# A change to a kernel

A Trainium2 kernel in Tile. Each change is traced through the code before it is run; then its result is given, and at the end why.

## The inputs

From the reference program:

~~~python
D_MODEL = 1024
BATCH = 1
SEQ = 1024
DEPTH = 1
SB_HEADS = 4
SB_HD = 128
SB_W = SB_HEADS * SB_HD
SB_BLOCK = 128
GDN_HEADS = 4
GDN_HD = 128
GDN_W = GDN_HEADS * GDN_HD
GDN_CONV = 4
GDN_CHUNK = 64
GLA_HEADS = 4
GLA_KD = 128
GLA_VD = 256
GLA_KW = GLA_HEADS * GLA_KD
GLA_VW = GLA_HEADS * GLA_VD
GLA_RANK = 16
GLA_TAU = 16.0
GLA_CHUNK = 64
N_BRANCH = 3
RMS_EPS = 1e-6
L2_EPS = 1e-6
IN_SPLITS = (SB_W, SB_W, SB_W, SB_W,
             GDN_W, GDN_W, GDN_W, GDN_W, GDN_HEADS, GDN_HEADS,
             GLA_KW, GLA_KW, GLA_VW, GLA_VW, GLA_RANK,
             N_BRANCH * D_MODEL)
N_IN = sum(IN_SPLITS)
kernel_name = "hybrid_sb_gdn_gla_adaln"
_drawn_inputs = setup_inputs
def setup_inputs(seed: int = 0) -> dict:
    key = jax.random.key(seed)
    ks = jax.random.split(key, 24)
    L, D = DEPTH, D_MODEL
    nrm = lambda k, shape, s: jax.random.normal(k, shape, jnp.float32) * s
    dt = jnp.exp(jax.random.uniform(ks[10], (L, GDN_HEADS), jnp.float32,
                                    minval=math.log(1e-3), maxval=math.log(1e-1)))
    return {
        "x": nrm(ks[0], (BATCH, SEQ, D), 1.0),
        "c": nrm(ks[1], (BATCH, D), 1.0),
        "ada_w": nrm(ks[2], (L, D, 3 * D), 0.5 * D ** -0.5),
        "ada_b": nrm(ks[3], (L, 3 * D), 0.02),
        "norm_g": 1.0 + nrm(ks[4], (L, D), 0.02),
        "w_in": nrm(ks[5], (L, D, N_IN), D ** -0.5),
        "sb_qnorm": 1.0 + nrm(ks[6], (L, SB_HD), 0.02),
        "sb_knorm": 1.0 + nrm(ks[7], (L, SB_HD), 0.02),
        "gdn_conv": nrm(ks[8], (L, GDN_CONV, 3 * GDN_W), GDN_CONV ** -0.5),
        "gdn_a_log": jnp.log(jax.random.uniform(ks[9], (L, GDN_HEADS), jnp.float32,
                                                minval=1.0, maxval=16.0)),
        "gdn_dt_bias": dt + jnp.log(-jnp.expm1(-dt)),
        "gdn_onorm": 1.0 + nrm(ks[11], (L, GDN_HD), 0.02),
        "gla_w2": nrm(ks[12], (L, GLA_RANK, GLA_KW), GLA_RANK ** -0.5),
        "gla_b": nrm(ks[13], (L, GLA_KW), 0.1),
        "gla_onorm": 1.0 + nrm(ks[14], (L, GLA_VD), 0.02),
        "merge_b": nrm(ks[15], (L, N_BRANCH * D), 0.1),
        "proj_sb": nrm(ks[16], (L, SB_W, D), SB_W ** -0.5),
        "proj_gdn": nrm(ks[17], (L, GDN_W, D), GDN_W ** -0.5),
        "proj_gla": nrm(ks[18], (L, GLA_VW, D), GLA_VW ** -0.5),
        "w_out": nrm(ks[19], (L, D, D), D ** -0.5),
    }
def setup_inputs(seed=0):
    import zlib
    import numpy as np
    out = dict(_drawn_inputs(seed))
    spreads = {}
    factors = {'ada_b': 3.805,
     'norm_g': 8.0,
     'sb_qnorm': 8.0,
     'sb_knorm': 8.0,
     'gdn_a_log': 3.799,
     'gdn_onorm': 8.0,
     'gla_b': 8.0,
     'gla_onorm': 8.0,
     'merge_b': 8.0}
    for name, (base, spread) in spreads.items():
        noise = np.random.default_rng([zlib.crc32(name.encode()), seed]).standard_normal(out[name].shape)
        drawn = base * np.exp(spread * noise) if base else spread * noise
        out[name] = __import__('jax').numpy.asarray(drawn.astype(out[name].dtype))
    for name, factor in factors.items():
        out[name] = (out[name] * factor).astype(out[name].dtype)
    return out
~~~

## The kernel

This version passes the check below. Parts that the changes do not touch are left out, as marked.

~~~python
import math
from contextlib import ExitStack
import numpy as np
import concourse.bass as bass
import concourse.bacc as bacc
import concourse.tile as tile
from concourse import mybir
from concourse._compat import with_exitstack
from concourse.bass_utils import run_bass_kernel_spmd
F32 = mybir.dt.float32
F32R = mybir.dt.float32r
BF16 = mybir.dt.bfloat16
AF = mybir.ActivationFunctionType
ALU = mybir.AluOpType
AX = mybir.AxisListType
P = 128
D = 1024
T = 1024
KT = D // P
HALF = 512
NH = 4
RANK = 16
CH = T // P
NEG = -1.0e30
EPS = 1e-6
EARLY = [(g, d) for g in (1, 0, 2) for d in range(KT)]
FILL = (5, 1, 4, 0, 0, 0, 0, 0, 0, 4)
PLAIN = (2, 2)
O_SQ, O_SK, O_SV, O_SZ = 0, 512, 1024, 1536
O_DQ, O_DK, O_DV, O_DZ = 2048, 2560, 3072, 3584
O_DB, O_DA = 4096, 4100
O_LQ, O_LK, O_LV, O_LZ, O_LR = 4104, 4616, 5128, 6152, 7176
O_MG = 7192
COLS = {}
for _name, _n in (("norm_g", 8), ("ada_b", 24), ("sb_qnorm", 1), ("sb_knorm", 1), ("conv", 48),
                  ("gdn_onorm", 1), ("gla_b", 4), ("gla_onorm", 2), ("merge_b", 24),
                  ("a_log", 1), ("dt_bias", 1)):
    COLS[_name] = sum(v[1] for v in COLS.values()), _n
NCOL = sum(v[1] for v in COLS.values())
CONST = {}
for _name, _n in (("ident", 128), ("strict", 128), ("inclT", 128), ("glam", 192), ("gdnm", 32), ("par", 2), ("blk", 4)):
    CONST[_name] = sum(v[1] for v in CONST.values()), _n
NCONST = sum(v[1] for v in CONST.values())
@with_exitstack
def kernel_body(ctx: ExitStack, tc: tile.TileContext, xT: bass.AP, c: bass.AP,
                             adaT: bass.AP, w_in: bass.AP, cols: bass.AP, consts: bass.AP,
                             gla_w2: bass.AP, proj_sb: bass.AP, proj_gdn: bass.AP,
                             proj_gla: bass.AP, w_out: bass.AP, outT: bass.AP):
    nc = tc.nc
    cp = ctx.enter_context(tc.tile_pool(name="cp", bufs=1))
    hp = ctx.enter_context(tc.tile_pool(name="hp", bufs=16))
    wp = ctx.enter_context(tc.tile_pool(name="wp", bufs=6))
    mp = ctx.enter_context(tc.tile_pool(name="mp", bufs=2))
    sp = ctx.enter_context(tc.tile_pool(name="sp", bufs=2))
    pa = ctx.enter_context(tc.tile_pool(name="pa", bufs=2, space=bass.MemoryType.PSUM))
    pl = ctx.enter_context(tc.tile_pool(name="pl", bufs=3, space=bass.MemoryType.PSUM))
    pt = ctx.enter_context(tc.tile_pool(name="pt", bufs=1, space=bass.MemoryType.PSUM))
    pm = ctx.enter_context(tc.tile_pool(name="pm", bufs=2, space=bass.MemoryType.PSUM))
    dp = ctx.enter_context(tc.tile_pool(name="dp", bufs=1, space=bass.MemoryType.DRAM))
    ctx.enter_context(tc.manual_schedule(engines={mybir.EngineType.PE}))
    ONE_MID = ("w0", "w2", "w3", "w4", "w5", "w7", "v5")
    def big(tag, w=1024, dt=F32):
        return mp.tile([P, w], dt, tag=tag, name=tag, bufs=3 if tag == "u5" else 2)
    def mid(tag, w=512, dt=F32):
        return sp.tile([P, w], dt, tag=tag, name=tag, bufs=1 if tag in ONE_MID else 3 if tag in ("c0", "c8", "c9") else 2)
    def bank(pool, tag, *shape):
        return pool.tile([P, *shape], F32, tag=tag, name=tag)
    clock = [0.0]
    tr_held = [0.0]
    def tr_free():
        while tr_held[0] > clock[0]:
            yield tr_held[0] - clock[0]
    def tr_hold(ns):
        tr_held[0] = clock[0] + ns
    def mm(out, lhsT, rhs, cost, **kw):
        clock[0] += cost
        return nc.tensor.matmul(out, lhsT=lhsT, rhs=rhs, **kw)
    col = cp.tile([P, NCOL], F32, name="col")
# ... lines 79 to 86 left out
    cst = cp.tile([P, NCONST], F32, name="cst")
    nc.scalar.dma_start(out=cst, in_=consts)
    def K(name):
        o, n = CONST[name]
        return cst[:, o:o + n]
    def C(name, i=0, n=1):
        o = COLS[name][0] + i
        return col[:, o:o + n]
    ident = K("ident")
    def pe_t(out, in_):
        clock[0] += 109
        k = in_.shape[0]
        nc.tensor.transpose(out=out, in_=in_, identity=ident[:k, :k])
    identb = cp.tile([P, P], BF16, name="identb")
    nc.vector.tensor_copy(out=identb, in_=ident)
    strictb = cp.tile([P, P], BF16, name="strictb")
    nc.vector.tensor_copy(out=strictb, in_=K("strict"))
    ones = cp.tile([P, P], F32, name="ones")
    nc.vector.memset(ones, 1.0)
    one_c = ones[:, 0:1]
    eps_c = cp.tile([P, 1], F32, name="eps_c")
    nc.vector.memset(eps_c, EPS)
    mhalf = cp.tile([P, 16], F32, name="mhalf")
    nc.vector.memset(mhalf, -0.5)
    zero_c = cp.tile([P, 1], F32, name="zero_c")
    nc.vector.memset(zero_c, 0.0)
    DA = slice(64, 64 + NH)
    DB = slice(32, 32 + NH)
    na = cp.tile([P, 1], F32, name="na")
    nc.scalar.activation(out=na[DA, :], in_=C("a_log")[DA, :], func=AF.Exp)
    c_row = big("u8")
    for hf in range(2):
        sl = slice(hf * HALF, (hf + 1) * HALF)
        ps = bank(pm, "mx", HALF)
        mm(ps, ones[0:1, :], crow[0:1, sl], 858, start=True, stop=True)
        nc.scalar.activation(out=c_row[:, sl], in_=ps, func=AF.Silu)
    def split(hi, lo, raw, scale=None):
        if scale is None:
            nc.scalar.copy(out=hi, in_=raw)
            nc.vector.tensor_sub(out=lo, in0=raw, in1=hi.bitcast(F32))
        else:
            nc.scalar.activation(out=hi, in_=raw, func=AF.Copy, scale=scale)
            nc.vector.scalar_tensor_tensor(out=lo, in0=raw, scalar=scale, in1=hi.bitcast(F32),
                                           op0=ALU.mult, op1=ALU.subtract)
    def raw_tile():
        return wp.tile([P, 4, P], F32, tag="raw", name="raw", bufs=8)
    def w_tile():
        return wp.tile([P, 2, 4, P], F32R, tag="w", name="w")
    def load_raw(src, k0):
        raw = raw_tile()
        nc.sync.dma_start(out=raw, in_=src[k0 * P:(k0 + 4) * P, :].rearrange("(k p) n -> p k n", p=P))
        return raw
    def load_half(hi, lo, src, k0):
        split(hi, lo, load_raw(src, k0))
    def load_w(src, kt=KT):
        ws = []
        for k0 in range(0, kt, 4):
            w = w_tile()
            load_half(w[:, 0], w[:, 1], src, k0)
            ws.append(w)
        return ws
    def load_tm(offs):
        whi, wlo = ([w_tile().rearrange("p a k n -> p (a k n)").rearrange("p (k n) -> p k n", k=4)
                     for _ in range(2)] for _ in range(2))
        for i, o in enumerate(offs):
            cs = slice(i * P, (i + 1) * P)
            for j in range(2):
                load_half(whi[j][:, :, cs], wlo[j][:, :, cs], w_in[:, o:o + P], 4 * j)
        return whi, wlo
    h_hi, h_lo = [], []
    def run_cm(w, evac, rhs=None, kt=KT, soon=None):
        r_hi, r_lo = rhs or (h_hi, h_lo)
        late = getattr(evac, "late", None)
        for hf in range(2):
            sl = slice(hf * HALF, (hf + 1) * HALF)
            ps = bank(pa, "acc", HALF)
            n = 0
            for k in range(kt):
                for a, r in ((0, r_hi), (0, r_lo), (1, r_hi)):
                    mm(ps, w[k // 4][:, a, k % 4, :], r[k][:, sl], 216, start=(n == 0),
                       stop=(n == 3 * kt - 1))
                    n += 1
                    if n == 18 and hf == 0 and late is not None:
                        late()
                    if n % 6 == 0 and n < 3 * kt:
                        yield
            evac(hf, sl, ps)
            if hf == 0 and soon is not None:
                for _ in range(3):
                    soon()
            yield
    def run_tm(w, evac):
        whi, wlo = w
        late = getattr(evac, "late", None)
        for t2 in range(CH // 2):
            ps = bank(pa, "acc", HALF)
            for j in range(2):
                ts = slice((2 * t2 + j) * P, (2 * t2 + j + 1) * P)
                n = 0
                for k in range(KT):
                    for r, b in ((h_hi, whi), (h_hi, wlo), (h_lo, whi)):
                        mm(ps[:, j * 256:(j + 1) * 256], r[k][:, ts], b[k // 4][:, k % 4, :], 109,
                           start=(n == 0), stop=(n == 3 * KT - 1))
                        n += 1
                        if n == 12 and j == 1 and late is not None:
# ... lines 192 to 196 left out
    def cm_in(o, evac):
        return (lambda: load_w(w_in[:, o:o + P])), (lambda w: run_cm(w, evac()))
    def tm_in(offs, evac):
        return (lambda: load_tm(offs)), (lambda w: run_tm(w, evac()))
    done = {}
    def dense(units):
        groups = [(g, name, reqs) for name, gs in units for g, reqs in gs]
        loaded = [groups[0][0][0]()]
        for i, ((_, run), name, reqs) in enumerate(groups):
            if i + 1 < len(groups):
                loaded.append(groups[i + 1][0][0]())
            while not all(r in done for r in reqs):
                yield "blocked"
            yield from run(loaded[i])
            loaded[i] = None
            if i + 1 == len(groups) or groups[i + 1][1] != name:
                done[name] = clock[0]
    def emit(tasks, filler):
        live, waiting = [], list(tasks)
        while live or waiting:
            for t in list(waiting):
                name, gen, reqs, lag = t
                if all(r in done for r in reqs):
                    ready = max([done[r] for r in reqs] + [0.0]) + lag
                    live.append([ready, len(tasks) - len(waiting), name, gen()])
                    waiting.remove(t)
            live.sort(key=lambda e: e[:2])
            if not live or live[0][0] > clock[0]:
                got = next(filler, "end")
                if got not in ("blocked", "end"):
                    continue
                assert live, [t[0] for t in waiting]
                clock[0] = max(clock[0], live[0][0])
            e = live[0]
            wait = next(e[3], None)
            if wait is None:
                live.remove(e)
                done[e[2]] = clock[0]
# ... lines 235 to 238 left out
    def copy_to(dst, **kw):
        def f(hf, sl, ps):
            if kw:
                nc.scalar.activation(out=dst[:, sl], in_=ps, func=AF.Copy, **kw)
            else:
                nc.scalar.copy(out=dst[:, sl], in_=ps)
        return f
    def rstd_cols(out, ss, n, inv):
        nc.vector.tensor_scalar(out=out, in0=ss, scalar1=inv, scalar2=EPS,
                                op0=ALU.mult, op1=ALU.add)
        nc.gpsimd.tensor_tensor(out=out, in0=out, in1=mhalf[:, 0:n], op=ALU.pow)
    def v3(ap, c=4):
        return ap.rearrange("p (c t) -> p c t", c=c)
    def colb(ap, n, w):
        return ap.unsqueeze(2).broadcast_to([P, n, w])
    mod = cp.tile([P, 24], F32, name="mod")
    def conditioning(j, t_w="u6", t_p="u3"):
        aw = big(t_w)
        nc.sync.dma_start(out=aw, in_=adaT[j * P:(j + 1) * P, :])
        junk = big(t_p)
        nc.vector.tensor_tensor_reduce(out=junk, in0=aw, in1=c_row, scale=1.0, scalar=0.0,
                                       op0=ALU.mult, op1=ALU.add, accum_out=mod[:, j:j + 1])
        nc.vector.tensor_add(out=mod[:, j:j + 1], in0=mod[:, j:j + 1], in1=C("ada_b", j))
    warm = cp.tile([P, 1], F32, name="warm")
# ... lines 263 to 285 left out
    amp = cp.tile([P, KT], F32, name="amp")
# ... lines 287 to 290 left out
    for k in range(KT):
        conditioning(k)
        conditioning(8 + k)
        raw = raw_tile()
# ... lines 295 to 304 left out
        hi = hp.tile([P, T], F32R, tag="h", name="h_hi")
        lo = hp.tile([P, T], F32R, tag="h", name="h_lo")
# ... lines 307 to 334 left out
    def conv_silu(r, i, h):
        t = big(f"u{1 + i}")
        j = 4 * (4 * i + h)
        nc.vector.tensor_scalar(out=t, in0=r[:, 0:T], scalar1=C("conv", j), scalar2=None,
                                op0=ALU.mult)
        for tap in range(1, 4):
            nc.vector.scalar_tensor_tensor(out=t, in0=r[:, tap:tap + T],
                                           scalar=C("conv", j + tap), in1=t,
                                           op0=ALU.mult, op1=ALU.add)
        return t
    def silu(*ts):
        for t in ts:
            nc.scalar.activation(out=t, in_=t, func=AF.Silu)
# ... lines 348 to 352 left out
            def fz(hf, sl, ps):
                cz(hf, sl, ps)
                if hf == 1:
                    silu(*st["qkv"], z)
# ... lines 357 to 360 left out
        def f(hf, sl, ps):
            cp_(hf, sl, ps)
            if hf == 1:
                st["qkv"][i] = conv_silu(r, i, h)
        return f
    def gdn_groups(st):
        h = st["h"]
        reqs = [[f"G.{kind}{h - 2}.1"] if h >= 2 else [] for kind in "vvss"]
        return [(cm_in(o + h * P, lambda i=i: gdn_evac(st, i)), r)
                for (i, o), r in zip(((0, O_DQ), (2, O_DV), (1, O_DK), (3, O_DZ)), reqs)]
    G = [{"h": h, "qkv": [None] * 3} for h in range(NH)]
# ... lines 372 to 378 left out
    raw = big("u7").rearrange("p (k n) -> p k n", k=KT)
# ... lines 380 to 385 left out
    lr_d = dp.tile([3 * RANK, T], F32, name="lr_d")
    w2_d = dp.tile([3 * RANK, HALF], F32, name="w2_d")
# ... lines 388 to 393 left out
    gam_d = dp.tile([NH, T], F32, name="gam_d")
# ... lines 395 to 397 left out
    def small_evac(hf, sl, ps):
        raw = mid("v0")
        nc.scalar.copy(out=raw[0:96, :], in_=ps[0:96, :])
        nc.gpsimd.tensor_copy(out=rows[DB, sl], in_=raw[DB, :])
        nc.gpsimd.tensor_scalar(out=gt[0][DA, sl], in0=raw[DA, :], scalar1=C("dt_bias")[DA, :],
                                scalar2=None, op0=ALU.add)
        parts = [mid("v3", dt=F32R)[0:RANK, :] for _ in range(2)]
        split(*parts, raw[0:RANK, :])
        for i, n in enumerate((0, 1, 0)):
            nc.sync.dma_start(out=lr_d[i * RANK:(i + 1) * RANK, sl], in_=parts[n].bitcast(F32))
# ... lines 408 to 422 left out
    beta_c = cp.tile([P, CH, NH], F32, name="beta_c")
    gam_c = cp.tile([P, CH, NH], F32, name="gam_c")
    gneg_c = cp.tile([P, CH, NH], F32, name="gneg_c")
    ncoef_c = cp.tile([P, CH, NH], F32, name="ncoef_c")
# ... lines 427 to 441 left out
    g_dram = {e: dp.tile([P, T], F32, name=f"g_dram{e[0]}_{e[1]}") for e in EARLY}
    y_dram = [dp.tile([P, T], F32, name=f"y_dram{i}") for i in range(16)]
    def gdn_prep(st, q):
# ... lines 445 to 451 left out
        A = st["A"][:, hs]
# ... lines 453 to 497 left out
        ad = dp.tile([4, 8 * 2064], F32, tag="ad", name="ad", bufs=2)
        nc.sync.dma_start(out=ad[:, 0:P * P].rearrange("c (i t) -> i c t", t=P), in_=A3)
        L = mid("w0", 256)
# ... lines 501 to 520 left out
        for src in (Xl, Zl):
            xd = dp.tile([32, 256], F32, tag="xd", name="xd", bufs=4)
            nc.sync.dma_start(out=xd, in_=src[0:32, :])
            m["lanes"].append(xd)
    def gdn_inv(st, q):
# ... lines 526 to 528 left out
        A = st["A"][:, hs]
        A3 = v3(A)
        XZ = mid("w2", 256)
# ... lines 532 to 548 left out
        def blocks(ps, lhsT, rhs):
            for ch in range(4):
                for b in range(4):
                    bs = slice(32 * b, 32 * b + 32)
                    ts = slice(32 * ch, 32 * ch + 32)
                    mm(ps[bs, ts], lhsT[bs, ts], rhs[bs, ts], 34, start=True, stop=True,
                       tile_position=(32 * b, 32 * b))
        w_ps = bank(pl, "lv", P)
        blocks(w_ps, As, Zc)
        W = mid("w4", P)
        nc.scalar.copy(out=W, in_=w_ps)
# ... lines 560 to 565 left out
        QK, Z = qz[:, 0:HALF], qz[:, HALF:]
# ... lines 567 to 580 left out
        W = mid("w4", P)
# ... lines 582 to 610 left out
        nc.scalar.copy(out=W2[0:64, :], in_=w_ps[0:64, :])
# ... lines 612 to 619 left out
    def gdn_vq(st, q):
# ... lines 621 to 625 left out
        QK = m["QK"]
# ... lines 627 to 666 left out
    def gdn_scan(st, q):
# ... lines 668 to 671 left out
        S = st.get("S")
        o_ps = bank(pm, "mx", 4, P)
        for i in range(4):
            ts = slice(i * P, (i + 1) * P)
            ch = 4 * q + i
            if S is None:
                R = Vb[:, ts]
            else:
                s_ps = bank(pm, "mx", P)
                mm(s_ps, kT[:, ts], S, 218, start=True, stop=True)
                R = mid("r0", P)
# ... lines 683 to 702 left out
            S = st.get("S")
# ... lines 704 to 711 left out
        ps = bank(pt, "tr", 4, P)
# ... lines 713 to 715 left out
        sl = slice(q * HALF, (q + 1) * HALF)
# ... lines 717 to 734 left out
    def gla_groups(st):
        h = st["h"]
        def q_evac():
            st["q"] = big("u1")
            return copy_to(st["q"], scale=P ** -0.5)
        def k_evac():
            st["k"] = big("u2")
            return copy_to(st["k"])
        def z_evac(e):
            z = big(f"u{3 + e}")
            st["z"].append(z)
            cz = copy_to(z)
            def f(hf, sl, ps):
                cz(hf, sl, ps)
                if e == hf == 1:
                    silu(*st["z"])
            return f
        def v_evac():
            st["v"] = [(big(t, dt=F32R), big(t, dt=F32R)) for t in ("u7", "u8")]
            def f(t2, ps):
                o = (t2 % 2) * HALF
                split(*(t[:, o:o + HALF] for t in st["v"][t2 // 2]), ps)
            return f
# ... lines 758 to 770 left out
        sl = slice(q * HALF, (q + 1) * HALF)
# ... lines 772 to 780 left out
        ps = bank(pt, "tr", HALF)
# ... lines 782 to 794 left out
    def gla_prep(st, q):
        h = st["h"]
        sl = slice(q * HALF, (q + 1) * HALF)
# ... lines 798 to 800 left out
        def small(li, lhs, rhs):
            for i in range(4):
                for b in range(4):
                    t0 = i * P + 32 * b
                    mm(lvl[i // 2][32 * b:32 * b + 32, i % 2, li, :], lhs[:, t0:t0 + 32],
                       rhs[:, t0:t0 + 32], 34, start=True, stop=True,
                       tile_position=(0, 32 * b))
# ... lines 808 to 811 left out
        for li, s in enumerate((64, 32, 16, 8, 4, 2, 1)):
            def v4(ap):
                return ap.rearrange("p (g two u) -> p g two u", two=2, u=s)
            f = mid("v1")
# ... lines 816 to 881 left out
        nc.scalar.copy(out=a3[0:64, :, 64:128], in_=off[0:64, :, 64:128])
        nc.scalar.copy(out=a3[0:32, :, 32:64], in_=off[0:32, :, 32:64])
        nc.scalar.copy(out=a3[64:96, :, 96:128], in_=off[64:96, :, 96:128])
# ... lines 885 to 889 left out
        ps = bank(pt, "tr", 4, P)
# ... lines 891 to 894 left out
    def gla_scan(st, q):
        h = st["h"]
        qe, kdT, att, egl = st[q]
        outs = []
        def mm3(out, lhsT, rhs, start=True, stop=True):
            for n, (a, b) in enumerate(((0, 0), (0, 1), (1, 0))):
                mm(out, lhsT[a], rhs[b], 109, start=start and n == 0, stop=stop and n == 2)
        for i in range(4):
# ... lines 903 to 908 left out
            S = st.get("S")
# ... lines 910 to 947 left out
    def sb_groups(st):
        h = st["h"]
        def v_evac():
            sb_v[h // 2] = [big("u7"), big("u8")]
            def f(t2, ps):
                o = (t2 % 2) * HALF
                nc.scalar.copy(out=sb_v[h // 2][t2 // 2][:, o:o + HALF], in_=ps)
            return f
        def qk_evac():
            st["q"] = big("u1", dt=F32R), big("u0", 1032, F32R)
            st["k"] = big("u2", dt=F32R), big("u3", dt=F32R)
            pend = []
            def tail(t2, n):
                tr_hold(2750)
                tr = bank(pt, "tr", 2, 2, P)
                for i in range(4):
                    pe_t(tr[:, i % 2, i // 2, :], n[:, i * P:(i + 1) * P])
                ts = slice(t2 * 256, (t2 + 1) * 256)
                for e, (n, g) in enumerate((("q", "sb_qnorm"), ("k", "sb_knorm"))):
                    split(*(t[:, ts] for t in st[n]), tr[:, e].rearrange("p c t -> p (c t)"), C(g))
            def f(t2, ps):
                p4 = v3(ps)
                ss = mid("c2", 4)
# ... lines 971 to 979 left out
                pend.append((t2, n))
            def late():
                if pend:
                    tail(*pend.pop())
            f.late = st["late"] = late
            return f
        def z_evac():
            z = st["z"] = big("u4")
            def f(hf, sl, ps):
                nc.scalar.activation(out=z[:, sl], in_=ps, func=AF.Sigmoid)
                nc.vector.tensor_mul(out=z[:, sl], in0=z[:, sl], in1=ps)
            f.late = st["late"]
            return f
# ... lines 993 to 996 left out
        gs = [(tm_in([O_SQ + h * P, O_SK + h * P], qk_evac), rq), (cm_in(O_SZ + h * P, z_evac), rz)]
# ... lines 998 to 1000 left out
    def sb_mix(st):
# ... lines 1002 to 1027 left out
        for qb in range(CH):
# ... lines 1029 to 1047 left out
            for b0, nb, wT in wTs:
                for i in range(nb):
                    kb = b0 + i
                    v0 = (kb % 4) * 256 + (h % 2) * P
                    v = sb_v[h // 2][kb // 4][:, v0:v0 + P]
                    mm(o_ps[:, qb % 4, :], v, wT[:, i * P:(i + 1) * P], 218,
                       start=(kb == 0), stop=(kb == qb))
# ... lines 1055 to 1062 left out
    def early_part():
        if ahead:
            ahead[0]()
    def gate(gi, d):
        def evac():
            pend = []
            def f(hf, sl, ps):
                g = mid("v0")
                nc.scalar.activation(out=g, in_=ps, func=AF.Identity,
                                     bias=C("merge_b", gi * 8 + d))
                pend.append((sl, g))
                if hf == 1:
                    for sl, g in pend:
                        nc.scalar.activation(out=g, in_=g, func=AF.Sigmoid)
                        nc.sync.dma_start(out=g_dram[gi, d][:, sl], in_=g)
            return f
        o = O_MG + gi * D + d * P
        return (lambda: load_w(w_in[:, o:o + P])), (lambda w: run_cm(w, evac(), soon=early_part))
    HS = [slice(hf * HALF, (hf + 1) * HALF) for hf in range(2)]
    def fetch_gate(gi, d, tags):
        gs = [mid(t) for t in tags]
        for g, sl in zip(gs, HS):
            nc.sync.dma_start(out=g, in_=g_dram[gi, d][:, sl])
        return gs
    PRODUCTS = ("11", "s1", "s2", "s4", "s3", "12", "22")
    UNITS = ("b11", "t1", "t2", "b22", "t3", "b21", "t4")
    def strassen(src1, src2, rhs, prepare, read, before=None):
        def load():
            a = {}
            for key, k0, src in (("11", 0, src1), ("21", 0, src2), ("22", 4, src2), ("12", 4, src1)):
                a[key] = load_raw(src, k0)
            ws = []
            ahead.append(lambda: ws.append(part(a, len(ws))))
            return a, ws, prepare()
        def part(a, i):
            key = PRODUCTS[i]
            if key == "s1":
                a["s1"] = raw_tile()
                nc.vector.tensor_add(out=a["s1"], in0=a["21"], in1=a["22"])
            elif key == "s2":
                a["s2"] = raw_tile()
                nc.vector.tensor_sub(out=a["s2"], in0=a["s1"], in1=a["11"])
            elif key == "s4":
                nc.vector.tensor_sub(out=a["s2"], in0=a["12"], in1=a["s2"])
                a["s4"] = a["s2"]
            elif key == "s3":
                nc.vector.tensor_sub(out=a["21"], in0=a["11"], in1=a["21"])
                a["s3"] = a["21"]
            w = w_tile()
            split(w[:, 0], w[:, 1], a[key])
            return w
        def run(loaded):
            a, ws, context = loaded
            ahead.pop(0)
            while len(ws) < 3:
                ws.append(part(a, len(ws)))
            X, W = bank(pa, "acc", HALF), bank(pa, "acc", HALF)
            for i, unit in enumerate(UNITS):
                if before is not None:
                    before(i)
                if i + 3 < 7:
                    ws.append(part(a, i + 3))
                else:
                    early_part()
                ps = X if i in (0, 2, 4, 6) else W
                first, last = i in (0, 1, 5), i in (3, 5, 6)
                n = 0
                for p in range(4):
                    for v, r in ((0, 0), (0, 1), (1, 0)):
                        mm(ps, ws[i][:, v, p, :], rhs[p][unit][r], 216,
                           start=(first and n == 0), stop=(last and n == 11),
                           skip_group_check=True)
                        n += 1
                    if p == 1:
                        yield
                read(i, ps, context)
                yield
        return load, run
    def unit_tile(tag, dt=F32R):
        if tag == "h":
            return hp.tile([P, T], dt, tag="h", name="unit")
        return mp.tile([P, 1032 if tag == "u0" else T], dt, tag=tag, name=tag,
                       bufs=3 if tag == "u5" else 2)[:, 0:T]
    def new_unit(tag):
        u = unit_tile(tag)
        return u[:, 0:HALF], u[:, HALF:]
    def load_unit(tag, src):
        hi, lo = new_unit(tag)
        raw = lo.bitcast(F32)
        nc.sync.dma_start(out=raw, in_=src)
        nc.scalar.copy(out=hi, in_=raw)
        nc.vector.tensor_sub(out=lo, in0=raw, in1=hi.bitcast(F32))
        return hi, lo
    t_dram = {(n, p): {t: dp.tile([P, HALF], F32, name=f"{n}{t}_{p}") for t in ("t1", "t2", "t3", "t4")}
              for n in "hy" for p in range(4)}
    def differences(n, p, get):
        def flat():
            return raw_tile().rearrange("p k n -> p (k n)")
        def sub(out, a, b, t):
            nc.gpsimd.tensor_sub(out=out, in0=a, in1=b)
            nc.sync.dma_start(out=t_dram[n, p][t], in_=out)
        b12, b11 = get(flat(), 0, 1), get(flat(), 0, 0)
        sub(b11, b12, b11, "t1")
        b22 = get(flat(), 1, 1)
        sub(b12, b22, b12, "t3")
        sub(b22, b22, b11, "t2")
        b21 = get(flat(), 1, 0)
        sub(b21, b21, b22, "t4")
        return
        yield
    def h_differences(p):
        def get(out, i, j):
            k, sl = p + 4 * i, HS[j]
            nc.gpsimd.tensor_add(out=out, in0=h_hi[k][:, sl].bitcast(F32),
                                 in1=h_lo[k][:, sl].bitcast(F32))
            return out
        return differences("h", p, get)
    def y_differences(p):
        def get(out, i, j):
            nc.sync.dma_start(out=out, in_=y_dram[8 + p + 4 * i][:, HS[j]])
            return out
        return differences("y", p, get)
    h_c, gla_c, out_c = {}, {}, {}
    H_TAGS = {"t1": ("u7", "u7", "u8", "u8"), "t2": ("u0", "u0", "u1", "u1"),
              "t3": ("u2", "u2", "u3", "u3"), "t4": ("u4", "u4", "u6", "u6")}
    def h_operands():
        for p in range(4):
            h_c[p] = {name: (h_hi[k][:, sl], h_lo[k][:, sl])
                      for name, k, sl in (("b11", p, HS[0]), ("b21", p + 4, HS[0]),
                                          ("b22", p + 4, HS[1]))}
        for t in ("t1", "t2", "t3", "t4"):
            for p in range(4):
                h_c[p][t] = load_unit(H_TAGS[t][p], t_dram["h", p][t])
    def gate_pair(e1, e2):
        cols_ = [w_in[:, O_MG + gi * D + d * P:O_MG + gi * D + (d + 1) * P] for gi, d in (e1, e2)]
        def read(i, ps, c):
            if i < 3:
                r = c[i] = mid(("v2", "v3", "v1")[i])
                nc.scalar.copy(out=r, in_=ps)
                return
            b = {3: (0, 1), 4: (1, 1), 5: (0, 0), 6: (1, 0)}[i]
            if i < 6:
                g = r = c[{3: 2, 4: 1, 5: 0}[i]]
                nc.vector.tensor_add(out=r, in0=r, in1=ps)
            else:
                r, g = ps, mid("v0")
            gi, d = (e1, e2)[b[0]]
            nc.scalar.activation(out=g, in_=r, func=AF.Sigmoid, bias=C("merge_b", gi * 8 + d))
            nc.sync.dma_start(out=g_dram[gi, d][:, HS[b[1]]], in_=g)
        return strassen(*cols_, h_c, dict, read)
    merged = {}
    def block(p, i, j):
        return merged[p + 4 * i][:, HS[j]]
    GLA_TAGS = {"b11": ("u7", "u7", "u8", "u8"), "t1": ("u0", "u0", "u1", "u1"),
                "t2": ("u2", "u2", "u3", "u3"), "b22": ("u4", "u4", "u6", "u6"),
                "t3": ("u5", "u5", "u5", "h"), "b21": ("h",) * 4, "t4": ("h",) * 4}
    MERGED_TAGS = ("h", "h", "h", "h", "h", "h", "h", "u7")
    OUT_TAGS = [("h",) * 7, ("h", "h", "u5", "u5", "u5", "u8", "u8"),
                ("u0", "u0", "u1", "u1", "u2", "u2", "u7"),
                ("h", "h", "h", "h", "u3", "u3", "u4")]
    def gla_operands(names):
        for name in names:
            for p in range(4):
                if name[0] == "t":
                    src = t_dram["y", p][name]
                else:
                    src = y_dram[8 + p + 4 * (name[1] == "2")][:, HS[name[2] == "2"]]
                c = gla_c.setdefault(p, {})
                if name not in c and (GLA_TAGS[name][p] != "h") == (names is FIRST_UNITS):
                    c[name] = load_unit(GLA_TAGS[name][p], src)
    FIRST_UNITS = ("b11", "t1", "t2", "b22", "t3")
    def gla_pair(p):
        def read(i, ps, c):
            if i == 0:
                c["g"] = [fetch_gate(2, d, ("v0", "v1")) for d in (p, p + 4)]
                for d in (p, p + 4):
                    merged[d] = unit_tile(MERGED_TAGS[d], F32)
            if i < 3:
                r = c[i] = mid("v3" if i == 1 else "v2")
                nc.scalar.copy(out=r, in_=ps)
                return
            b = {3: (0, 1), 4: (1, 1), 5: (0, 0), 6: (1, 0)}[i]
            if i < 6:
                r = c[{3: 2, 4: 1, 5: 0}[i]]
                nc.vector.tensor_add(out=r, in0=r, in1=ps)
            else:
                r = ps
            nc.vector.tensor_mul(out=block(p, *b), in0=c["g"][b[0]][b[1]], in1=r)
        return strassen(*(proj_gla[:, d * P:(d + 1) * P] for d in (p, p + 4)), gla_c, dict, read)
    ys = {}
    Y_TAGS = {4: ("u8", "u0", "u1", "u2"), 0: ("u3", "u4", "u6", "h")}
    def load_y(yi):
        hi, lo = [], []
        for k, tag in enumerate(Y_TAGS[yi]):
            a, b = unit_tile(tag), unit_tile(tag)
            raw = b.bitcast(F32)
            nc.sync.dma_start(out=raw, in_=y_dram[yi + k])
            nc.scalar.copy(out=a, in_=raw)
            nc.vector.tensor_sub(out=b, in0=raw, in1=a.bitcast(F32))
            hi.append(a)
            lo.append(b)
        return hi, lo
    def proj_group(gi, proj, yi, d):
        def load():
            return load_w(proj[:, d * P:(d + 1) * P], 4)
        def run(w):
            if yi not in ys:
                ys[yi] = load_y(yi)
            g = fetch_gate(gi, d, ("v0", "v1"))
            def evac(hf, sl, ps):
                t = mid("v4")
                nc.vector.tensor_mul(out=t, in0=g[hf], in1=ps)
                add = nc.gpsimd if gi == 0 and d < 6 else nc.vector
                add.tensor_add(out=merged[d][:, sl], in0=merged[d][:, sl], in1=t)
            yield from run_cm(w, evac, ys[yi], 4, soon=early_part)
            if gi == 0 and d >= 4:
                out_operands(d - 4)
        return load, run
    def out_operands(p):
        tags = iter(OUT_TAGS[p])
        b11, b12, b21, b22 = (block(p, i, j) for i in range(2) for j in range(2))
        t1, t2 = mid("v2"), mid("v3")
        out_c[p] = {}
        def put(name, src):
            hi, lo = out_c[p][name] = new_unit(next(tags))
            split(hi, lo, src)
        put("b11", b11)
        nc.vector.tensor_sub(out=t1, in0=b12, in1=b11)
        put("t1", t1)
        nc.vector.tensor_sub(out=t2, in0=b22, in1=t1)
        put("t2", t2)
        put("b22", b22)
        nc.vector.tensor_sub(out=b12, in0=b22, in1=b12)
        nc.vector.tensor_sub(out=t2, in0=b21, in1=t2)
        put("t3", b12)
        put("b21", b21)
        put("t4", t2)
    def out_pair(p):
        ds = (p, p + 4)
        def prepare():
            xr = [[mid("v0"), mid("v1")], [mid("v2"), mid("v3")]]
            for d, row in zip(ds, xr):
                for x, sl in zip(row, HS):
                    nc.sync.dma_start(out=x, in_=xT[d * P:(d + 1) * P, sl])
            return xr
        def read(i, ps, xr):
            b = {0: (0, 0), 1: (1, 1), 2: (0, 1), 3: (0, 1), 4: (1, 1), 5: (0, 0), 6: (1, 0)}[i]
            x, d = xr[b[0]][b[1]], ds[b[0]]
            w = HALF // 2 if p == 3 and i == 6 else HALF
            for t0 in range(0, HALF, w):
                ts = slice(t0, t0 + w)
                nc.vector.scalar_tensor_tensor(out=x[:, ts], in0=ps[:, ts],
                                               scalar=mod[:, 16 + d:17 + d], in1=x[:, ts],
                                               op0=ALU.mult, op1=ALU.add)
                if i >= 3:
                    t1 = b[1] * HALF + t0
                    nc.sync.dma_start(out=outT[d * P:(d + 1) * P, t1:t1 + w], in_=x[:, ts])
        return strassen(*(w_out[:, d * P:(d + 1) * P] for d in ds), out_c, prepare, read)
    def after(fn, group):
        load, run = group
        def with_fn(w):
            fn()
            yield from run(w)
        return load, with_fn
    def final_groups():
        late = EARLY[sum(FILL):]
        plain = [gate(*e) for e in late[:PLAIN[0] + PLAIN[1]]]
        pairs = late[sum(PLAIN):]
        assert len(pairs) % 2 == 0
        gs = [after(h_operands, plain[0])] + plain[1:PLAIN[0]]
        gs += [gate_pair(*pairs[i:i + 2]) for i in range(0, len(pairs), 2)]
        gs += [after(lambda: gla_operands(FIRST_UNITS), plain[PLAIN[0]])] + plain[PLAIN[0] + 1:]
        gs += [after(lambda: gla_operands(("t3", "b21", "t4")), gla_pair(0))]
        gs += [gla_pair(p) for p in range(1, 4)]
        order = [d for p in range(4) for d in (p, p + 4)]
        gs += [proj_group(1, proj_gdn, 4, d) for d in order]
        gs += [proj_group(0, proj_sb, 0, d) for d in order]
        gs += [out_pair(p) for p in range(4)]
        return [(g, ["S.m3"]) for g in gs]
    L = [{"h": h, "z": []} for h in range(NH)]
    SB = [{"h": h} for h in range(NH)]
    def gate_cond():
        for j in range(16, 24):
            conditioning(j, "u6", "u5")
        return
        yield
    done["D.G0"] = clock[0]
    tasks = [("gates", gates, [], 0), ("cond", gate_cond, ["gates"], 1000)]
    halves = [(h, q) for h in range(NH) for q in range(2)]
    def prev(n, k, kind):
        return [f"{kind}{halves[n - k][0]}.{halves[n - k][1]}"] if n >= k else []
    for n, (h, q) in enumerate(halves):
        g, key = G[h], f"{h}.{q}"
        tasks.append((f"G.a{key}", lambda g=g, q=q: gdn_prep(g, q),
                      ["gates", "cond", f"D.G{h}"] + prev(n, 1, "G.a") + prev(n, 3, "G.s"), 3000))
        tasks.append((f"G.b{key}", lambda g=g, q=q: gdn_inv(g, q),
                      [f"G.a{key}"] + prev(n, 1, "G.b") + prev(n, 2, "G.s"),
                      22000 if n else 30000))
        tasks.append((f"G.v{key}", lambda g=g, q=q: gdn_vq(g, q),
                      [f"G.b{key}"] + prev(n, 1, "G.v") + prev(n, 2, "G.s"), 0))
        tasks.append((f"G.s{key}", lambda g=g, q=q: gdn_scan(g, q),
                      [f"G.v{key}"] + prev(n, 1, "G.s"), 1050))
    for n, (h, q) in enumerate(halves):
        g, key = L[h], f"{h}.{q}"
        tasks.append((f"L.w{key}", lambda g=g, q=q: gla_decay(g, q),
                      [f"D.Lq{h}"] + prev(n, 1, "L.w")
                      + (prev(n, 2, "L.s") if n >= 2 else [f"G.s3.{n}", "G.v3.1"]), 400))
        tasks.append((f"L.p{key}", lambda g=g, q=q: gla_prep(g, q),
                      [f"L.w{key}"] + prev(n, 1, "L.p"), 7300))
        tasks.append((f"L.s{key}", lambda g=g, q=q: gla_scan(g, q),
                      [f"L.p{key}", f"D.Lz{h}", f"D.Lv{h}"] + prev(n, 1, "L.s"), 2500))
    for h in range(NH):
        tasks.append((f"S.m{h}", lambda g=SB[h]: sb_mix(g),
                      [f"D.S{h}"] + ([f"S.m{h - 1}"] if h else ["L.s3.1"]), 1200))
    for p in range(4):
        tasks.append((f"T.h{p}", lambda p=p: h_differences(p), [f"D.Lv{p}"], 0))
        tasks.append((f"T.y{p}", lambda p=p: y_differences(p), ["L.s3.1", f"D.S{min(p, 2)}"], 0))
    used = iter(EARLY[:sum(FILL)])
    def fill(n):
        return [("early", [(gate(*next(used)), []) for _ in range(n)])]
    S = [(f"D.S{h}", sb_groups(SB[h])) for h in range(NH)]
    emit(tasks, dense([("D.G1", gdn_groups(G[1]))] + fill(FILL[0])
                      + [("D.G2", gdn_groups(G[2]))] + fill(FILL[1])
                      + [("D.G3", gdn_groups(G[3]))] + fill(FILL[2])
                      + [u for h in range(NH)
                         for u in gla_groups(L[h]) + fill(FILL[3 + h])]
                      + S[0:1] + fill(FILL[7]) + S[1:3] + fill(FILL[8]) + S[3:] + fill(FILL[9])
                      + [("final", final_groups())]))
def _constants():
# ... lines 1392 to 1397 left out
    def level(s, first, second):
        return (first // (2 * s) == second // (2 * s)) & (first % (2 * s) < s) & (second % (2 * s) >= s)
# ... lines 1400 to 1404 left out
def _columns(a):
    def tiles(v):
        return v.reshape(-1, P).T
    def rows(v):
        r = np.zeros((P, 1), v.dtype)
        r[64:64 + NH, 0] = v
        return r
    parts = {"norm_g": tiles(a["norm_g"][0]), "ada_b": tiles(a["ada_b"][0]),
             "sb_qnorm": tiles(a["sb_qnorm"][0]), "sb_knorm": tiles(a["sb_knorm"][0]),
             "conv": a["gdn_conv"][0].reshape(4, 12, P).transpose(2, 1, 0).reshape(P, 48),
             "gdn_onorm": tiles(a["gdn_onorm"][0]), "gla_b": tiles(a["gla_b"][0]),
             "gla_onorm": tiles(a["gla_onorm"][0]), "merge_b": tiles(a["merge_b"][0]),
             "a_log": rows(a["gdn_a_log"][0]), "dt_bias": rows(a["gdn_dt_bias"][0])}
    return np.concatenate([parts[n] for n in COLS], axis=1)
def kernel(**inputs):
    a = {n: np.asarray(v) for n, v in inputs.items()}
    feeds = {"xT": a["x"][0].T, "c": a["c"], "adaT": a["ada_w"][0].T, "w_in": a["w_in"][0],
             "cols": _columns(a), "consts": _constants(), "gla_w2": a["gla_w2"][0],
             "proj_sb": a["proj_sb"][0], "proj_gdn": a["proj_gdn"][0],
             "proj_gla": a["proj_gla"][0], "w_out": a["w_out"][0]}
    nc = bacc.Bacc("TRN2", target_bir_lowering=False, num_devices=1,
                   dynamic_dma_scratch_size=1024)
    arrays, args = {}, []
    for name, v in feeds.items():
        v = np.ascontiguousarray(v)
        arrays[f"in_{name}"] = v
        args.append(nc.dram_tensor(f"in_{name}", v.shape, mybir.dt.from_np(v.dtype),
                                   kind="ExternalInput").ap())
    args.append(nc.dram_tensor("out_0", (D, T), F32, kind="ExternalOutput").ap())
# ... lines 1434 to 1438 left out
~~~

## The check

Each version is built for the chip and then run in the instruction-level simulator with its race detector on. The run must end, and the outputs must be finite and agree with the reference within bounds. A version can fail by a data race, a semaphore race, a deadlock, NaN or inf, wrong values, a read of memory that it has not written, or a refusal by the build. The simulator fills memory that was never written with NaN and refuses most reads of bytes that still belong to an earlier tile. Tile gives a tile its slot at its first write; tiles of one tag take their slots in the order in which the code first writes them, while other ready work may be reordered; a deadlock over slots is found when the kernel is built. The race detector takes semaphore waits and drains, with what follows from them, as order. Queue order serves between TensorE's matmuls and transposes, except in the row-tile case below; on another engine it does not order a compute instruction's write after an earlier compute instruction's read, whatever the distance. It also counts as data races, when nothing orders them, two engines on one PSUM bank and 32-partition quadrant, reads included; two matmuls from different row tiles of one tiling mode into one bank and quadrant; and two Pool instructions in which different Q7 cores both read or both write the same 16 partitions, the cores being counted from each operand's start partition. A wait on an engine's compute instruction covers its earlier compute instructions. Most reads of SBUF or PSUM bytes last written under another tensor's name are refused, padding included.

## Change 1, to the kernel above

~~~diff
--- before.py
+++ after.py
@@ -24,8 +24,7 @@
 NEG = -1.0e30
 EPS = 1e-6
 EARLY = [(g, d) for g in (1, 0, 2) for d in range(KT)]
-FILL = (5, 1, 4, 0, 0, 0, 0, 0, 0, 4)
-PLAIN = (2, 2)
+FILL = (5, 1, 4, 0, 0, 0, 2, 1, 1, 4)
 O_SQ, O_SK, O_SV, O_SZ = 0, 512, 1024, 1536
 O_DQ, O_DK, O_DV, O_DZ = 2048, 2560, 3072, 3584
 O_DB, O_DA = 4096, 4100
@@ -128,6 +127,12 @@
             nc.scalar.activation(out=hi, in_=raw, func=AF.Copy, scale=scale)
             nc.vector.scalar_tensor_tensor(out=lo, in0=raw, scalar=scale, in1=hi.bitcast(F32),
                                            op0=ALU.mult, op1=ALU.subtract)
+    def split_dma(hi, lo, raw):
+        nc.scalar.copy(out=hi, in_=raw)
+        nc.scalar.activation(out=lo, in_=hi.bitcast(F32), func=AF.Copy, scale=-1.0)
+        nc.gpsimd.dma_start(out=lo, in_=raw, accum_op=ALU.add)
+    def flat(t):
+        return t.rearrange("p k n -> p (k n)")
     def raw_tile():
         return wp.tile([P, 4, P], F32, tag="raw", name="raw", bufs=8)
     def w_tile():
@@ -138,11 +143,14 @@
         return raw
     def load_half(hi, lo, src, k0):
         split(hi, lo, load_raw(src, k0))
-    def load_w(src, kt=KT):
+    def load_w(src, kt=KT, by_dma=False):
         ws = []
         for k0 in range(0, kt, 4):
             w = w_tile()
-            load_half(w[:, 0], w[:, 1], src, k0)
+            if by_dma:
+                split_dma(flat(w[:, 0]), flat(w[:, 1]), flat(load_raw(src, k0)))
+            else:
+                load_half(w[:, 0], w[:, 1], src, k0)
             ws.append(w)
         return ws
     def load_tm(offs):
@@ -1086,7 +1094,7 @@
         return gs
     PRODUCTS = ("11", "s1", "s2", "s4", "s3", "12", "22")
     UNITS = ("b11", "t1", "t2", "b22", "t3", "b21", "t4")
-    def strassen(src1, src2, rhs, prepare, read, before=None):
+    def strassen(src1, src2, rhs, prepare, read, by_dma=False):
         def load():
             a = {}
             for key, k0, src in (("11", 0, src1), ("21", 0, src2), ("22", 4, src2), ("12", 4, src1)):
@@ -1109,7 +1117,10 @@
                 nc.vector.tensor_sub(out=a["21"], in0=a["11"], in1=a["21"])
                 a["s3"] = a["21"]
             w = w_tile()
-            split(w[:, 0], w[:, 1], a[key])
+            if by_dma:
+                split_dma(flat(w[:, 0]), flat(w[:, 1]), flat(a[key]))
+            else:
+                split(w[:, 0], w[:, 1], a[key])
             return w
         def run(loaded):
             a, ws, context = loaded
@@ -1118,8 +1129,6 @@
                 ws.append(part(a, len(ws)))
             X, W = bank(pa, "acc", HALF), bank(pa, "acc", HALF)
             for i, unit in enumerate(UNITS):
-                if before is not None:
-                    before(i)
                 if i + 3 < 7:
                     ws.append(part(a, i + 3))
                 else:
@@ -1154,62 +1163,26 @@
         nc.vector.tensor_sub(out=lo, in0=raw, in1=hi.bitcast(F32))
         return hi, lo
     t_dram = {(n, p): {t: dp.tile([P, HALF], F32, name=f"{n}{t}_{p}") for t in ("t1", "t2", "t3", "t4")}
-              for n in "hy" for p in range(4)}
+              for n in "y" for p in range(4)}
     def differences(n, p, get):
-        def flat():
-            return raw_tile().rearrange("p k n -> p (k n)")
         def sub(out, a, b, t):
-            nc.gpsimd.tensor_sub(out=out, in0=a, in1=b)
+            nc.vector.tensor_sub(out=out, in0=a, in1=b)
             nc.sync.dma_start(out=t_dram[n, p][t], in_=out)
-        b12, b11 = get(flat(), 0, 1), get(flat(), 0, 0)
+        b12, b11 = get(flat(raw_tile()), 0, 1), get(flat(raw_tile()), 0, 0)
         sub(b11, b12, b11, "t1")
-        b22 = get(flat(), 1, 1)
+        b22 = get(flat(raw_tile()), 1, 1)
         sub(b12, b22, b12, "t3")
         sub(b22, b22, b11, "t2")
-        b21 = get(flat(), 1, 0)
+        b21 = get(flat(raw_tile()), 1, 0)
         sub(b21, b21, b22, "t4")
         return
         yield
-    def h_differences(p):
-        def get(out, i, j):
-            k, sl = p + 4 * i, HS[j]
-            nc.gpsimd.tensor_add(out=out, in0=h_hi[k][:, sl].bitcast(F32),
-                                 in1=h_lo[k][:, sl].bitcast(F32))
-            return out
-        return differences("h", p, get)
     def y_differences(p):
         def get(out, i, j):
             nc.sync.dma_start(out=out, in_=y_dram[8 + p + 4 * i][:, HS[j]])
             return out
         return differences("y", p, get)
-    h_c, gla_c, out_c = {}, {}, {}
-    H_TAGS = {"t1": ("u7", "u7", "u8", "u8"), "t2": ("u0", "u0", "u1", "u1"),
-              "t3": ("u2", "u2", "u3", "u3"), "t4": ("u4", "u4", "u6", "u6")}
-    def h_operands():
-        for p in range(4):
-            h_c[p] = {name: (h_hi[k][:, sl], h_lo[k][:, sl])
-                      for name, k, sl in (("b11", p, HS[0]), ("b21", p + 4, HS[0]),
-                                          ("b22", p + 4, HS[1]))}
-        for t in ("t1", "t2", "t3", "t4"):
-            for p in range(4):
-                h_c[p][t] = load_unit(H_TAGS[t][p], t_dram["h", p][t])
-    def gate_pair(e1, e2):
-        cols_ = [w_in[:, O_MG + gi * D + d * P:O_MG + gi * D + (d + 1) * P] for gi, d in (e1, e2)]
-        def read(i, ps, c):
-            if i < 3:
-                r = c[i] = mid(("v2", "v3", "v1")[i])
-                nc.scalar.copy(out=r, in_=ps)
-                return
-            b = {3: (0, 1), 4: (1, 1), 5: (0, 0), 6: (1, 0)}[i]
-            if i < 6:
-                g = r = c[{3: 2, 4: 1, 5: 0}[i]]
-                nc.vector.tensor_add(out=r, in0=r, in1=ps)
-            else:
-                r, g = ps, mid("v0")
-            gi, d = (e1, e2)[b[0]]
-            nc.scalar.activation(out=g, in_=r, func=AF.Sigmoid, bias=C("merge_b", gi * 8 + d))
-            nc.sync.dma_start(out=g_dram[gi, d][:, HS[b[1]]], in_=g)
-        return strassen(*cols_, h_c, dict, read)
+    gla_c, out_c = {}, {}
     merged = {}
     def block(p, i, j):
         return merged[p + 4 * i][:, HS[j]]
@@ -1264,7 +1237,7 @@
         return hi, lo
     def proj_group(gi, proj, yi, d):
         def load():
-            return load_w(proj[:, d * P:(d + 1) * P], 4)
+            return load_w(proj[:, d * P:(d + 1) * P], 4, True)
         def run(w):
             if yi not in ys:
                 ys[yi] = load_y(yi)
@@ -1272,31 +1245,37 @@
             def evac(hf, sl, ps):
                 t = mid("v4")
                 nc.vector.tensor_mul(out=t, in0=g[hf], in1=ps)
-                add = nc.gpsimd if gi == 0 and d < 6 else nc.vector
-                add.tensor_add(out=merged[d][:, sl], in0=merged[d][:, sl], in1=t)
+                nc.vector.tensor_add(out=merged[d][:, sl], in0=merged[d][:, sl], in1=t)
+                for piece in pieces[:2]:
+                    piece()
+                del pieces[:2]
             yield from run_cm(w, evac, ys[yi], 4, soon=early_part)
             if gi == 0 and d >= 4:
                 out_operands(d - 4)
+            if gi == 0 and d == KT - 1:
+                for piece in pieces:
+                    piece()
         return load, run
+    pieces = []
     def out_operands(p):
         tags = iter(OUT_TAGS[p])
         b11, b12, b21, b22 = (block(p, i, j) for i in range(2) for j in range(2))
-        t1, t2 = mid("v2"), mid("v3")
+        t = {}
         out_c[p] = {}
         def put(name, src):
             hi, lo = out_c[p][name] = new_unit(next(tags))
-            split(hi, lo, src)
-        put("b11", b11)
-        nc.vector.tensor_sub(out=t1, in0=b12, in1=b11)
-        put("t1", t1)
-        nc.vector.tensor_sub(out=t2, in0=b22, in1=t1)
-        put("t2", t2)
-        put("b22", b22)
-        nc.vector.tensor_sub(out=b12, in0=b22, in1=b12)
-        nc.vector.tensor_sub(out=t2, in0=b21, in1=t2)
-        put("t3", b12)
-        put("b21", b21)
-        put("t4", t2)
+            split_dma(hi, lo, src)
+        def form(name, tag, a, b):
+            def piece():
+                src = t[name] = mid(tag)
+                nc.vector.tensor_sub(out=src, in0=a() if callable(a) else a,
+                                     in1=b() if callable(b) else b)
+                put(name, src)
+            return piece
+        pieces.extend([lambda: put("b11", b11), form("t1", "v2", b12, b11),
+                       form("t2", "v3", b22, lambda: t["t1"]), lambda: put("b22", b22),
+                       form("t3", "v2", b22, b12), lambda: put("b21", b21),
+                       form("t4", "v4", b21, lambda: t["t2"])])
     def out_pair(p):
         ds = (p, p + 4)
         def prepare():
@@ -1317,7 +1296,7 @@
                 if i >= 3:
                     t1 = b[1] * HALF + t0
                     nc.sync.dma_start(out=outT[d * P:(d + 1) * P, t1:t1 + w], in_=x[:, ts])
-        return strassen(*(w_out[:, d * P:(d + 1) * P] for d in ds), out_c, prepare, read)
+        return strassen(*(w_out[:, d * P:(d + 1) * P] for d in ds), out_c, prepare, read, True)
     def after(fn, group):
         load, run = group
         def with_fn(w):
@@ -1325,13 +1304,8 @@
             yield from run(w)
         return load, with_fn
     def final_groups():
-        late = EARLY[sum(FILL):]
-        plain = [gate(*e) for e in late[:PLAIN[0] + PLAIN[1]]]
-        pairs = late[sum(PLAIN):]
-        assert len(pairs) % 2 == 0
-        gs = [after(h_operands, plain[0])] + plain[1:PLAIN[0]]
-        gs += [gate_pair(*pairs[i:i + 2]) for i in range(0, len(pairs), 2)]
-        gs += [after(lambda: gla_operands(FIRST_UNITS), plain[PLAIN[0]])] + plain[PLAIN[0] + 1:]
+        gs = [gate(*e) for e in EARLY[sum(FILL):]]
+        gs[0] = after(lambda: gla_operands(FIRST_UNITS), gs[0])
         gs += [after(lambda: gla_operands(("t3", "b21", "t4")), gla_pair(0))]
         gs += [gla_pair(p) for p in range(1, 4)]
         order = [d for p in range(4) for d in (p, p + 4)]
@@ -1375,7 +1349,6 @@
         tasks.append((f"S.m{h}", lambda g=SB[h]: sb_mix(g),
                       [f"D.S{h}"] + ([f"S.m{h - 1}"] if h else ["L.s3.1"]), 1200))
     for p in range(4):
-        tasks.append((f"T.h{p}", lambda p=p: h_differences(p), [f"D.Lv{p}"], 0))
         tasks.append((f"T.y{p}", lambda p=p: y_differences(p), ["L.s3.1", f"D.S{min(p, 2)}"], 0))
     used = iter(EARLY[:sum(FILL)])
     def fill(n):
@@ -1423,7 +1396,7 @@
              "proj_sb": a["proj_sb"][0], "proj_gdn": a["proj_gdn"][0],
              "proj_gla": a["proj_gla"][0], "w_out": a["w_out"][0]}
     nc = bacc.Bacc("TRN2", target_bir_lowering=False, num_devices=1,
-                   dynamic_dma_scratch_size=1024)
+                   dynamic_dma_scratch_size=4096)
     arrays, args = {}, []
     for name, v in feeds.items():
         v = np.ascontiguousarray(v)
~~~

### Trace

1. Hunks in order.
- `FILL` becomes (5,1,4,0,0,0,2,1,1,4) and `PLAIN` goes.
- `split_dma` is new: two ACT writes and one accumulating Pool-queue DMA. `flat` becomes shared.
- `load_w` and `strassen` gain `by_dma`; the `before` hook goes.
- `t_dram` keeps only "y", and `differences` subtracts on VectorE.
- `h_differences`, `h_operands` and `gate_pair` are removed, with task `T.h`.
- The weights of `proj_group`, w_out weights and out operands use `split_dma`.
- `out_operands` becomes seven queued `pieces`, with tags v2, v3, v2, v4.
- `final_groups` has plain gates only.
- DMA scratch goes from 1024 to 4096.

2. Do the gates still cover all 24 entries? sum(FILL) = 5+1+4+2+1+1+4 = 18, and every index 0..9 is consumed: 0, 1, 2, 3+h, 7, 8, 9. `EARLY[18:]` is (2,2)..(2,7), six groups. Each `g_dram` is written once. `gla_pair` fetches gate 2 for p and p+4 after all of them in program order. Gates 1 and 0 are all in the fills. Closed.

3. Is anything removed still referenced? `h_c` was used only in `h_operands` and `gate_pair`. `t_dram["h", p]` was used only by the removed code. `before` had no caller. The local `flat()` is replaced by `flat(raw_tile())`. Names resolve.

4. Do added gates collide over v0? `pend` keeps one v0 tile from half 0 until after the second activation of half 1. With two slots, a task's v0 tile can sit in the other one, and the gate's second write waits for its release. FILL[6] places two gates beside GLA tasks, whose v0 use is in left-out lines. The printed lines show no tile there whose release needs the gate's own evacuation. Not closable further.

5. `split_dma` arithmetic. `hi` is raw rounded to F32R. `lo` = Copy(-1.0·hi), already representable in F32R. The DMA then adds raw, giving raw − hi, the same value as the old subtraction, stored as F32R. The Trainium skill's DMA page allows accumulate and cast only from GpSimd, and a float32r destination counts as a cast; `nc.gpsimd.dma_start` is that queue. Both sides are SBUF: PSUM is never the source, since `src` is a `raw`, `merged` or `mid` tile. Whether the builder takes cast and accumulate together is not stated.

6. Shapes. `w[:, 0]` is [128,4,128] with contiguous inner dims, flat to [128,512]. `flat(load_raw(...))` matches. `new_unit` gives [128,512] halves, and blocks are [128,512]. No destination element repeats. Each partition is one 2048-byte run, so descriptors are few.

7. Is the accumulate ordered against its neighbours? The skill's DMA page warns that an accumulate reads and later writes its destination, so other accesses must wait on its semaphore. Here ACT writes `lo`, the DMA writes `lo`, then the matmul reads `lo` under the same tile; Tile tracks these write-write and read-write pairs. `a["s2"]` is read by a DMA at i=2 and overwritten by `nc.vector.tensor_sub(out=a["s2"]...)` for s4: a tracked WAR on a DMA. `a["21"]` is overwritten for s3 after s1's read. Ordered by semaphores.

8. Run `pieces`. order is 0,4,1,5,2,6,3,7. After d=4: 7 queued. d=1 pops 2+2, leaving 3. d=5 pops 2+1, leaving 0, then p=1 is queued. d=2 and d=6 do the same, then d=3 and d=7. After d=7, p=3 queues 7, and `d == KT - 1` runs all. `out_pair(0)` runs afterwards and finds every `out_c[p][unit]`. During gi=1 groups `pieces` is empty.

9. Are the values of the pieces right? t1 = b12−b11; t2 = b22−t1; t3 = b22−b12; t4 = b21−t2. The old code gave the same four, with t3 formed in place in b12. Merged blocks of pair p are complete only after d=p+4's evac, and `out_operands` is called after that `run_cm`. `t["t1"]` is resolved late, when written.

10. Slots of v2, v3 and v4 (two each). In d=3: t1(v2), t2(v3) for p=2. Before d=7 runs, `out_pair(0)` prepare writes xr into v2 and v3. In d=7: t3 takes v2 from t1, whose readers (t2's subtraction, ACT, DMA) are all earlier; t4 takes v4 and reads t2 in v3. Then p=3: t1(v2) follows t3(p=2), t2(v3) follows t2(p=2), whose last reader is t4(p=2). xr keeps one slot of each throughout. `out_pair(1)` prepares only after p=3's pieces. No cycle.

11. Slots of "h" (16). GLA units take 1+4+4 = 9 and merged 7. Afterwards ys[0] takes 2 and p=0 takes 7 of the nine released. p=1 needs 2: merged[0] and merged[4], whose last readers are p=0's pieces, ended in d=5 before p=1 begins. p=3 needs 4: merged 1,5,2,6, released by the p=1 and p=2 pieces. u3 and u4 for p=3 wait for ys[0], whose last matmuls are d=7's, emitted before them. p=2 takes u0..u2 from ys[4], plus the u7 slot beside merged[7]. The delayed pieces preserve the release order.

12. GLA operands. FIRST_UNITS are loaded inside the first late gate, whose requirement is `S.m3`; SB tiles are by then read in program order. The h-tag units load in `gla_pair(0)`, after the last gate's reads of `h_hi` and `h_lo`. t3 with p=3 is skipped the first time and taken the second. `T.y` has lag 0 and its requirements precede the final filler work, so `t_dram` is written before `load_unit`.

13. `differences` on VectorE: `sub(b11, b12, b11)` is the same shape in place. Two SBUF inputs start in partition 0, one quadrant. b12 is overwritten only after t1 used it; b22 after t3 used it. The DMA to `t_dram` reads tiles not overwritten until slot release. Raw tiles: four per call, eight slots.

14. w and raw rings. Part order is unchanged; releases of raw now also wait for the Pool DMA, which waits on ACT's two writes and raw. No path back.

15. Space. hp 65536, wp 40960, mp 8256+57344+12288 = 77888, v0–v5 22528: 206912 bytes. Growth is 3072 from scratch, if counted per partition; no new tag is added. The remaining cp and sp tiles are partly left out, so the total cannot be formed.

16. Weighing: no certain fault found. The remaining risks are the builder's handling of an accumulate into F32R, the 3 KiB scratch growth, and v0 beside unseen GLA lines. The riskiest new access is `nc.gpsimd.dma_start(out=lo, in_=raw, accum_op=ALU.add)`; its issuing engine is the legal one, and Tile's dependence on the `lo` tile closes its ordering. The forecast is a pass.

Verdict before the run: it passes the check (chance of passing: 73 in 100).

### Result

The version passed the check. It also gave the right result on a Trainium2 chip.

## Why change 1 passed

A near version deadlocked:

~~~text
DeadlockException: Deadlock detected!
Tile v3_14884 (needed by I-14885, InstTensorTensor from kernel.py::1271) is waiting for a slot of tag 'v3' (without tag= or offset=, a tile's tag is its name) of pool 'sp' (bufs=2); all of that tag's slots are held by v3_14796, v3_14817.
Tile v0_15081 (needed by I-15085, InstDMACopy from kernel.py::1285) is waiting for a slot of tag 'v0' (without tag= or offset=, a tile's tag is its name) of pool 'sp' (bufs=2); all of that tag's slots are held by v0_14814, v0_14934.
[cut]
~~~

From that version to this one:

~~~diff
--- before.py
+++ after.py
@@ -1276,5 +1276,5 @@
                        form("t2", "v3", b22, lambda: t["t1"]), lambda: put("b22", b22),
                        form("t3", "v2", b22, b12), lambda: put("b21", b21),
-                       form("t4", "v3", b21, lambda: t["t2"])])
+                       form("t4", "v4", b21, lambda: t["t2"])])
     def out_pair(p):
         ds = (p, p + 4)
~~~

The fragile place is the `t4` piece of pair 2. `dense` loads the next group before it runs the present one, so `out_pair(0)`'s `prepare` writes one tile each of v0 to v3 before `proj_group` d=7 runs. By then d=3 has run four pieces of p=2, among them t2 in v3. With two v3 slots, one holds t2 and the other holds `xr`.

In d=7 the remaining pieces t3, b21 and t4 run. t4 reads t2 (`form("t4", "v4", b21, lambda: t["t2"])`). With tag v3 it would need a slot that only its own read of t2 can free, while `xr` is freed only by `out_pair(0)`, whose units need later pieces.

That matches the message: v3_14884, needed by the tensor-tensor I-14885, waits for v3_14796 and v3_14817, likely t2 and `xr`. The v0 wait is likely a later `prepare` queued behind the same stop.

Tag v4 avoids it, because the two v4 tiles before it are the `evac` temporaries of d=7, released by the `tensor_add` into `merged`. The deciding rule agrees with the message: a tile takes its slot at its first write, and its tag's slots free only after their last readers.

The trace in hindsight. The forecast was right. Step 10 decided it: it placed `out_pair(0)`'s `prepare` before d=7, kept one v2 and one v3 slot for `xr`, and put t4 in v4 while it reads t2 in v3. Recounted, steps 2, 8, 11 and 15 hold: 18 filled and 6 late gates, pops of 2+2 then 2+1, 9+7 h tiles, 206912 bytes. The pass settles the doubts of steps 5 and 15: accumulation into a float32r tile is accepted, and the scratch growth fits. It also settles the v0 order that step 4 left partly to unseen GLA lines. Step 16 named the accumulate as the riskiest access; the near version shows the v3 slot was at least as tight.

To carry over. When operand forming is cut into delayed pieces, list for each piece the tiles it reads and writes by tag at the moment it runs, including what the next group's load already holds. A piece that reads a tile and writes a new one of the same two-slot tag needs the other slot free.
